# A change to a kernel

A Trainium2 kernel in Tile. Each change is traced through the code before it is run; then its result is given, and at the end why.

## The inputs

From the reference program:

~~~python
D_MODEL = 1024
BATCH = 1
SEQ = 256
DEPTH = 1
SSM_EXPAND = 2
SSM_D_INNER = SSM_EXPAND * D_MODEL
SSM_HEAD_DIM = 64
SSM_HEADS = SSM_D_INNER // SSM_HEAD_DIM
SSM_GROUPS = 4
SSM_HPG = SSM_HEADS // SSM_GROUPS
SSM_STATE = 128
SSM_CONV = 4
SSM_CHUNK = 128
SSM_CONV_DIM = SSM_D_INNER + 2 * SSM_GROUPS * SSM_STATE
NSA_HEADS = 16
NSA_HEAD_DIM = 64
NSA_WIDTH = NSA_HEADS * NSA_HEAD_DIM
NSA_KV_GROUPS = 2
NSA_HPG = NSA_HEADS // NSA_KV_GROUPS
NSA_KV_WIDTH = NSA_KV_GROUPS * NSA_HEAD_DIM
CMP_BLOCK = 32
CMP_STRIDE = 16
CMP_HIDDEN = 256
SEL_BLOCK = 64
SEL_TOPK = 4
WINDOW = 512
NSA_QBLOCK = 64
ROPE_THETA = 10000.0
MOE_GROUPS = 4
EXPERTS_PER_GROUP = 8
N_EXPERTS = MOE_GROUPS * EXPERTS_PER_GROUP
EXPERT_TOPK = 2
EXPERT_HIDDEN = 256
NORM_EPS = 1e-6
IN_SIZES = (SSM_D_INNER, SSM_CONV_DIM, SSM_HEADS, NSA_WIDTH, NSA_KV_WIDTH, NSA_KV_WIDTH, NSA_KV_WIDTH, NSA_KV_WIDTH, NSA_KV_WIDTH, NSA_KV_WIDTH, 3 * NSA_HEADS, D_MODEL, D_MODEL)
~~~

The reference program's inputs, by name, type and shape:

~~~text
x: float32 [1, 256, 1024]
c: float32 [1, 1024]
positions: int32 [1, 256]
w_ada: float32 [1, 1024, 6144]
b_ada: float32 [1, 6144]
norm1_g: float32 [1, 1024]
w_in: float32 [1, 1024, 9040]
conv_w: float32 [1, 4, 3072]
conv_b: float32 [1, 3072]
dt_bias: float32 [1, 32]
a_log: float32 [1, 32]
d_skip: float32 [1, 32]
ssm_norm_g: float32 [1, 2048]
w_ssm_out: float32 [1, 2048, 1024]
cmp_pe_k: float32 [1, 32, 64]
cmp_w1_k: float32 [1, 2048, 256]
cmp_w2_k: float32 [1, 256, 64]
cmp_pe_v: float32 [1, 32, 64]
cmp_w1_v: float32 [1, 2048, 256]
cmp_w2_v: float32 [1, 256, 64]
w_nsa_out: float32 [1, 1024, 1024]
w_o: float32 [1, 1024, 1024]
norm2_g: float32 [1, 1024]
w_router_group: float32 [1, 1024, 4]
b_router_group: float32 [1, 4]
w_router_expert: float32 [1, 1024, 32]
b_router_expert: float32 [1, 32]
w_exp_gate: float32 [1, 32, 1024, 256]
w_exp_up: float32 [1, 32, 1024, 256]
w_exp_down: float32 [1, 32, 256, 1024]
final_g: float32 [1024]
~~~

## The kernel

This version passes the check below. Parts that the changes do not touch are left out, as marked.

~~~python
from contextlib import ExitStack
from itertools import chain
import concourse.bass as bass
import concourse.tile as tile
from concourse import mybir
from concourse._compat import with_exitstack
F32 = mybir.dt.float32
F32R = mybir.dt.float32r
BF16 = mybir.dt.bfloat16
I32 = mybir.dt.int32
AF = mybir.ActivationFunctionType
OP = mybir.AluOpType
AX = mybir.AxisListType
PSUM = bass.MemoryType.PSUM
DRAM = bass.MemoryType.DRAM
D = 1024
# ... lines 17 to 21 left out
NE = 32
CAP = 32
NP0 = 12
NSLOT, NXTRA = 19, 4
WARM, WARMN = 1, 8
WN = 128
WARM0 = 6
WARM1 = 14
WARM2 = 1
# ... lines 31 to 48 left out
def R(ap):
    return ap.bitcast(F32R)
@with_exitstack
def tile_hybrid_block(ctx: ExitStack, tc: tile.TileContext, x, c, positions, w_ada, b_ada, norm1_g, w_in, conv_w,
                      conv_b, dt_bias, a_log, d_skip, ssm_norm_g, w_ssm_out, cmp_pe_k, cmp_w1_k, cmp_w2_k, cmp_pe_v,
                      cmp_w1_v, cmp_w2_v, w_nsa_out, w_o, norm2_g, w_router_group, b_router_group, w_router_expert,
                      b_router_expert, w_exp_gate, w_exp_up, w_exp_down, final_g, out, dbg=None):
    nc = tc.nc
    PE, V, A, G, SP = nc.tensor, nc.vector, nc.scalar, nc.gpsimd, nc.sync
# ... lines 58 to 60 left out
    psp = ctx.enter_context(tc.tile_pool(name="psp", bufs=1, space=PSUM))
# ... lines 62 to 64 left out
    csp = phase.enter_context(tc.tile_pool(name="csp", bufs=1))
    wk = phase.enter_context(tc.tile_pool(name="wk", bufs=1))
    def ps(b, name):
        return psp.tile([128, 512], F32, tag=f"b{b}", name=name)
    def work(shape, tag, name, bufs=1, dt=F32):
        return wk.tile(shape, dt, tag=tag, bufs=bufs, name=name)
    def const(shape, name, dt=F32):
        return csp.tile(shape, dt, name=name)
    def lasting(shape, name, dt=F32):
        return cst.tile(shape, dt, name=name)
    def stt(o, a, s, b, op0, op1):
        return V.scalar_tensor_tensor(o, a, s, b, op0=op0, op1=op1)
    def tt(o, a, b, op):
        return V.tensor_tensor(o, a, b, op=op)
    def ts(o, a, s1, op0, s2=None, op1=None):
        if op1 is None:
            return V.tensor_scalar(o, a, s1, None, op0=op0)
        return V.tensor_scalar(o, a, s1, s2, op0=op0, op1=op1)
    def warm(b, n):
        for _ in range(n):
            w = box["warm"]
            mm(b[:, 0:w.shape[1]], ident, w, True, True)
    def mm(o, l, r, start, stop):
        return PE.matmul(o, l, r, start=start, stop=stop)
    def dram(ap, off, dims):
        return bass.AP(tensor=ap.tensor, offset=ap.offset + off, ap=dims)
# ... lines 91 to 93 left out
    def mark(label):
        if "_marks" in dbg:
            dbg["_marks"].append((label, int(nc.get_next_instruction_name().split("-")[1])))
    free = [f"s{i}" for i in range(NSLOT)]
    tag_of, held, stream, box = {}, {}, [], {}
    st = {"keep": 0, "next": 0, "split": 0}
    def slot(name):
        tag = free.pop(0)
        tag_of[name] = tag
        return (big if tag[0] == "s" else box["xtra"]).tile([128, 2048], F32, tag=tag, name=name)
    def load_next():
        name, emit = stream[st["next"]]
        held[name] = slot(name)
# ... lines 107 to 114 left out
    def release(*names):
        for name in names:
            free.append(tag_of.pop(name))
            held.pop(name, None)
        pump()
# ... lines 120 to 124 left out
        def f(t):
            tv = t.rearrange("p (k n) -> p k n", k=8)
            for j in range(2):
                SP.dma_start(tv[:, :, j * 128:(j + 1) * 128],
                             dram(w_ada, j * 1024 + k * 128, [[6144, 128], [6144 * 128, 8], [1, 128]]))
        return f
    def ld(w, width, c0, n, k0=0, nk=8):
        def f(t):
            SP.dma_start(t[:, 0:nk * n].rearrange("p (k n) -> p k n", k=nk),
                         dram(w, c0 + k0 * 128 * width, [[width, 128], [width * 128, nk], [1, n]]))
        return f
    def ld_rows(w, e, pieces=1):
        def f(t):
            n = 2048 // pieces
            for j in range(pieces):
                SP.dma_start(t[:, j * n:(j + 1) * n], dram(w, e * D * 256 + j * n, [[2048, 128], [1, n]]))
# ... lines 141 to 144 left out
    for cb in range(4):
# ... lines 146 to 181 left out
    def split(src, shape, behind=None):
        h = wsp.tile([128, 1024], F32R, tag="wh", bufs=3, name="wh")[:, 0:shape[0] * shape[1]]
# ... lines 184 to 187 left out
            l = wsp.tile([128, 1024], F32R, tag="wl", bufs=2, name="wl")[:, 0:shape[0] * shape[1]]
        else:
            l = work([128, 1024], "wl3", "wl3", 1, F32R)[:, 0:shape[0] * shape[1]]
        hv, lv = (t.rearrange("p (a b) -> p a b", a=shape[0]) for t in (h, l))
# ... lines 192 to 201 left out
    X = slot("X")
    Xv = X.rearrange("p (t d) -> p t d", t=2)
# ... lines 204 to 211 left out
    ident = lasting([128, 128], "ident")
    G.affine_select(out=ident, in_=ones, pattern=[[1, 128]], compare_op=OP.is_equal, fill=0.0, base=0,
                    channel_multiplier=-1)
    box["warm"] = ident
    warm(ps(6, "warm"), WARM0)
# ... lines 217 to 219 left out
    G.affine_select(out=tri, in_=ones, pattern=[[1, 128]], compare_op=OP.is_ge, fill=0.0, base=0,
                    channel_multiplier=-1)
# ... lines 222 to 226 left out
    G.affine_select(out=maskn[:, 128:256], in_=maskn[:, 0:128], pattern=[[-1, 128]], compare_op=OP.is_ge, fill=BIG,
                    base=0, channel_multiplier=1)
    cval = const([128, 2, 16], "cval")
    G.memset(cval, 1.0)
    G.affine_select(out=cval, in_=cval, pattern=[[128, 2], [-16, 16]], compare_op=OP.is_ge, fill=0.0, base=-31,
                    channel_multiplier=1)
# ... lines 233 to 236 left out
    G.affine_select(out=rmask, in_=ones[:, 0:8], pattern=[[-16, 8]], compare_op=OP.is_ge, fill=0.0, base=0,
                    channel_multiplier=1)
    G.affine_select(out=rmask, in_=rmask, pattern=[[16, 8]], compare_op=OP.is_ge, fill=0.0, base=15,
                    channel_multiplier=-1)
# ... lines 241 to 246 left out
    iota64 = lasting([128, 64], "iota64")
    G.iota(iota64, pattern=[[1, 64]], base=-10000, channel_multiplier=0, allow_small_or_imprecise_dtypes=True)
    one16 = const([32, 1], "one16")
    G.affine_select(out=one16, in_=ones[0:32, 0:1], pattern=[[0, 1]], compare_op=OP.is_ge, fill=0.0, base=-16,
                    channel_multiplier=1)
    G.affine_select(out=one16, in_=one16, pattern=[[0, 1]], compare_op=OP.is_ge, fill=0.0, base=23,
                    channel_multiplier=-1)
    hpi = const([128, 1], "hpi")
    G.memset(hpi, HALF_PI)
    epsc = lasting([128, 1], "epsc")
    G.memset(epsc, EPS)
    b7 = ps(7, "cols1")
    PE.transpose(b7[:, 0:128], T1r, ident)
    box["warm"] = T1r
    warm(ps(6, "warm"), WARM1)
# ... lines 262 to 266 left out
    G.tensor_scalar(th, th, 0.5, 0.5, op0=OP.mult, op1=OP.add)
# ... lines 268 to 272 left out
        A.activation(o, ss, AF.Sqrt, bias=epsc, scale=1.0 / D)
# ... lines 274 to 436 left out
        A.activation(tn, q, AF.Tanh, scale=0.5)
        return q, tn
    def conv_silu(q, tn):
        G.tensor_tensor(tn, tn, q, op=OP.mult)
        G.tensor_tensor(q, tn, q, op=OP.add)
# ... lines 442 to 495 left out
    def weave(main, side, rate):
        acc = 0.0
        for _ in main:
# ... lines 499 to 531 left out
    for cb in range(4):
# ... lines 533 to 535 left out
    for _ in side:
# ... lines 537 to 539 left out
    QT = [slot("QTa"), slot("QTb")]
# ... lines 541 to 552 left out
    def side_rope():
# ... lines 554 to 567 left out
        A.activation(sink, ang, AF.Sin, scale=0.5)
        stt(ang, ang, -1.0, ang, OP.mult, OP.max)
        A.activation(cosk, ang, AF.Sin, bias=hpi, scale=-0.5)
# ... lines 571 to 576 left out
        def rope(o, a, lead, cos, sin, t):
            n = len(lead)
            cb, sb = (v[(slice(None),) + (None,) * n].to_broadcast([128, *lead, 32]) for v in (cos, sin))
# ... lines 580 to 658 left out
        A.activation(u_, u_, AF.Exp, scale=-1.0)
# ... lines 660 to 768 left out
        V.tensor_reduce(mc, PCf, axis=AX.X, op=OP.min)
        tt(PCf, PCf, mc[:, :, None].to_broadcast([128, 32, 16]), OP.subtract)
        A.activation(PCf, PCf, AF.Exp, scale=-1.0)
# ... lines 772 to 774 left out
        V.tensor_reduce(mc, PCf, axis=AX.X, op=OP.add)
# ... lines 776 to 787 left out
    def side_attn():
# ... lines 789 to 791 left out
        live = {}
        def scores(h):
            g = h // 8
            qv = R(QT[g]).rearrange("p (h t) -> p h t", h=8)[:, h % 8]
# ... lines 796 to 802 left out
            P = work([128, 768], "wA", f"P{h}", 4)
# ... lines 804 to 816 left out
        def weigh(h):
            P, sm, blk = live[h]
# ... lines 819 to 824 left out
        def turn(h):
            P = live[h][0]
            pa = ps(4, f"pa{h}")
            pb = ps(5, f"pb{h}")
            for s in range(2):
                PE.transpose(pa[:, s * 256:s * 256 + 128], P[:, s * 128:(s + 1) * 128], ident)
                PE.transpose(pa[:, s * 256 + 128:s * 256 + 256], P[:, 256 + s * 256:384 + s * 256], ident)
                PE.transpose(pb[:, s * 128:s * 128 + 128], P[:, 384 + s * 256:512 + s * 256], ident)
            A.activation(P[:, 0:512], pa, AF.Copy)
            V.tensor_copy(P[:, 512:768], pb[:, 0:256])
            live[h] = P
# ... lines 836 to 865 left out
    def ssd_norm(f):
# ... lines 867 to 869 left out
        A.activation(rh, rh, AF.Sqrt, bias=epsc[0:64], scale=1.0 / 512)
# ... lines 871 to 878 left out
        for j2 in range(2):
# ... lines 880 to 886 left out
            cs = slice(j2 * 1024, (j2 + 1) * 1024)
# ... lines 888 to 892 left out
    def side_ssd():
# ... lines 894 to 897 left out
        for g in range(4):
# ... lines 899 to 928 left out
            stt(cbm, b4[:, 0:256].rearrange("p (i t) -> p i t", i=2), 0.25,
                tri[:, None, :].to_broadcast([128, 2, 128]), OP.mult, OP.mult)
# ... lines 931 to 933 left out
            tt(we, acBv[:, 0, :, 127], acum[:, 0, g * 8:(g + 1) * 8], OP.subtract)
            A.activation(we, we, AF.Exp)
            A.activation(acB[:, 1024:2048], acB[:, 1024:2048], AF.Exp)
            for i in range(2):
                tt(XDv[:, i].rearrange("p (h d) -> p h d", h=8), bx[i].rearrange("p (h d) -> p h d", h=8),
                   hd[:, i, g * 8:(g + 1) * 8, None].to_broadcast([128, 8, 64]), OP.mult)
            yield
            XW = XD[:, 1024:1536]
            tt(XW.rearrange("p (h d) -> p h d", h=8), XDv[:, 0].rearrange("p (h d) -> p h d", h=8),
               we[:, :, None].to_broadcast([128, 8, 64]), OP.mult)
            b4 = ps(4, f"st{g}")
            mm(b4, bt, XW, True, True)
            tt(Ev[:, 0], Ev[:, 0], cbm[:, 0, None, :].to_broadcast([128, 8, 128]), OP.mult)
            ST = XD[:, 1536:2048]
            A.activation(ST, b4, AF.Copy)
            yield
            tt(Ev[:, 1], Ev[:, 1], cbm[:, 1, None, :].to_broadcast([128, 8, 128]), OP.mult)
            stt(acBv[:, 1], acBv[:, 1], 0.5, Bv[:, 4 + g, None, 128:256].to_broadcast([128, 8, 128]), OP.mult, OP.mult)
# ... lines 952 to 968 left out
            for jj in range(2):
                for j in range(2):
# ... lines 971 to 973 left out
                    stt(xs, xs, dcol[:, tl:tl + 1], by[jj][:, j * 256:(j + 1) * 256], OP.mult, OP.add)
                    stt(sz, xs, 0.5, sz, OP.mult, OP.mult)
# ... lines 976 to 983 left out
            A.activation(rs[32 * g:32 * g + 32], yb, AF.Copy)
            release(f"acB{g}", f"E{g}", f"XD{g}")
# ... lines 986 to 996 left out
    mark("xb")
# ... lines 998 to 1001 left out
    mark("z")
    SZ = box["SZ"] = [slot("SZa"), slot("SZb")]
    def z_evac(u, b):
        q = SZ[u // 4][:, (u % 4) * 512:(u % 4 + 1) * 512]
        A.activation(q, b, AF.Tanh, scale=0.5)
        stt(q, q, 1.0, b, OP.add, OP.mult)
    a2 = lasting([128, 32], "a2")
    sh2, sc2 = a2[:, 8:16], a2[:, 16:24]
    rw_ = lasting([128, 324], "rw")
    wrt, brt = rw_[:, 0:288].rearrange("p (k e) -> p k e", k=8), rw_[:, 288:324]
# ... lines 1012 to 1016 left out
    def router_weights():
        b = ps(7, "brow")
        for k in range(8):
            mm(b[:, 0:36], sh2[:, k:k + 1].to_broadcast([128, 128]), wrt[:, k], k == 0, k == 7)
        tt(brt, b[:, 0:36], brt, OP.add)
        tt(wrt, wrt, sc2[:, :, None].to_broadcast([128, 8, 36]), OP.mult)
    adR = drm.tile([4, 32, 128], F32, name="adR")
    adD = drm.tile([32, 128], F32, name="adD")
    def ada_use(n):
# ... lines 1026 to 1028 left out
        release(f"ad{j}{u}")
        rw = work([128, 256], "w1k", f"rwa{n}", 4)
        A.activation(rw, b[:, 0:256], AF.Copy)
        SP.dma_start(adR[:, 2 * n:2 * n + 2].rearrange("a r c -> a (r c)"), rw[0:128:32, :])
    def ada_out():
# ... lines 1034 to 1040 left out
        stt(aw[:, 0], aw[:, 0], one16, aw[:, 5], OP.add, OP.mult)
        A.dma_start(adD, aw[:, 0])
        b = ps(7, "adT")
        PE.transpose(b[:, 0:32], aw[:, 0], ident[0:32, 0:32])
# ... lines 1045 to 1048 left out
    for n, (nm, o) in enumerate(zga):
# ... lines 1050 to 1052 left out
        else:
            def ev(b, u=u, nm=nm[:2]):
                if u == 0:
                    box[nm] = slot(nm + "t")
# ... lines 1057 to 1060 left out
                A.activation(box[nm][:, u * 512:(u + 1) * 512], b, AF.Tanh, scale=0.5)
            items += fm_items(nm, ev)
            if nm == "ga3":
                items.append(((lambda: None), (lambda: release("HH", "HL")), None))
# ... lines 1065 to 1071 left out
    for u in range(4):
        def ev(b, u=u):
            q = slice(u * 512, (u + 1) * 512)
            TA = box["ga"]
            stt(TA[:, q], TA[:, q], 1.0, b, OP.add, OP.mult)
        items += fm_items(f"no{u}", ev, lambda: R(box["OH"]).rearrange("p (k t) -> p k t", k=8),
                          lambda: R(box["OL"]).rearrange("p (k t) -> p k t", k=8))
    items.append(((lambda: None), (lambda: release("OH", "OL")), None))
    hold = {}
    def yv(n, kh):
        return lambda: R(box[n][kh]).rearrange("p (k t) -> p k t", k=8)
    def so_items(u, kh):
        return fm_items(f"so{u}{kh}", lambda b: merge(u), yv("YH", kh), yv("YL", kh), bank=(7, 0, 1, 6)[u],
                        first=kh == 0, last=kh == 1, hold=hold.setdefault(u, {}))
    for u in range(3):
        items += so_items(u, 0)
    def bcast(o, r0, n):
        A.dma_start(o, bass.AP(tensor=adD.tensor, offset=adD.offset + r0 * 128, ap=[[0, 128], [1, n * 128]]))
    def turn_over():
        for _ in side:
            pass
        mark("so")
        phase.close()
        box["xtra"] = ctx.enter_context(tc.tile_pool(name="xtra", bufs=1))
        box["wk3"] = ctx.enter_context(tc.tile_pool(name="wk3", bufs=1))
        keep(1)
        free.extend(f"x{i}" for i in range(NXTRA))
        pump()
        G1 = box["G1"] = slot("G1")
        bcast(G1[:, 0:1024], 0, 8)
        one, tr, iotaG = G1[:, 1024:1152], G1[:, 1152:1280], G1[:, 1280:1296].rearrange("p (a b) -> p a b", a=2)
        ones2, triS = G1[:, 1296:1360].bitcast(BF16), G1[:, 1360:1424].bitcast(BF16)
        G.memset(one, 1.0)
        G.affine_select(out=tr, in_=one, pattern=[[1, 128]], compare_op=OP.is_gt, fill=0.0, base=0,
                        channel_multiplier=-1)
        G.tensor_copy(ones2, one)
        G.tensor_copy(triS, tr)
        G.iota(iotaG, pattern=[[0, 2], [1, 8]], base=-100, channel_multiplier=0,
               allow_small_or_imprecise_dtypes=True)
        low = G1[:, 1424:1488].rearrange("p (e j) -> p e j", e=8)
        G.affine_select(out=low, in_=one[:, 0:64].rearrange("p (e j) -> p e j", e=8), pattern=[[1, 8], [-1, 8]],
                        compare_op=OP.is_gt, fill=0.0, base=0, channel_multiplier=0)
        box.update(ones2=ones2, triS=triS, iotaG=iotaG, low=low)
    items.append(((lambda: None), turn_over, None))
    sq = lasting([128, 2, 2], "sq")
    def so_half():
        keep(3)
        release("YHa", "YLa")
        for n in ("MH", "ML", "GS"):
            box[n] = slot(n)
        keep(0)
        bcast(box["GS"], 8, 16)
    def merge(u):
        q, b, TG, TA, MH, ML = slice(u * 512, (u + 1) * 512), hold[u]["b"], *(box[n] for n in ("gs", "ga", "MH", "ML"))
        stt(TG[:, q], TG[:, q], 1.0, b, OP.add, OP.mult)
        tt(TA[:, q], TA[:, q], TG[:, q], OP.add)
        A.activation(R(MH)[:, q], TA[:, q], AF.Copy)
        tt(R(ML)[:, q], TA[:, q], MH[:, q], OP.subtract)
# ... lines 1130 to 1133 left out
    hb = {}
    def wo_items(kh, h):
        def piece(q):
            w = want(f"wo{kh}{h}").rearrange("p (k n) -> p k n", k=4)
            r = split(w[:, 2 * q:2 * q + 2], (2, 512))
            if q:
                release(f"wo{kh}{h}")
            return r
        def use(q, wh, wl):
            mhv, mlv = (R(box[n]).rearrange("p (k t) -> p k t", k=8) for n in ("MH", "ML"))
            for i in range(2):
                if kh == 0 and q == 0:
                    hb[i, h] = ps(2 + 2 * i + h, f"wo_p{i}{h}")
                t = slice(i * 128, i * 128 + 128)
                for kk in range(2):
                    k = kh * 4 + q * 2 + kk
                    mm(hb[i, h], mhv[:, k, t], wh[:, kk], k == 0, False)
                    mm(hb[i, h], mhv[:, k, t], wl[:, kk], False, False)
                    mm(hb[i, h], mlv[:, k, t], wh[:, kk], False, k == 7)
        return [((lambda q=q: piece(q)), (lambda a, b, q=q: use(q, a, b)), None) for q in range(2)]
    def wo_slots():
        keep(2)
        release("gst", "gat", "YHb", "YLb")
        box["HF"], box["HT"] = slot("HF"), slot("HT")
# ... lines 1158 to 1171 stand in the diff
            for j in range(4):
                PE.transpose(b[:, j * 128:(j + 1) * 128], Xv[:, i, h * 512 + j * 128:h * 512 + (j + 1) * 128], ident)
            o = HTv[:, 4 * h:4 * h + 4, i * 128:(i + 1) * 128]
            bv = b.rearrange("p (j t) -> p j t", j=4)
            if i:
                V.tensor_copy(o, bv)
            else:
                A.activation(o, bv, AF.Copy)
        for i in range(2):
            for k in range(4 * h, 4 * h + 4):
                mm(box["rout"][:, i * 36:(i + 1) * 36], HTv[:, k, i * 128:(i + 1) * 128], wrt[:, k],
                   i == 0 and k == 0, i == 1 and k == 7)
    for h in range(2):
        for kh in range(2):
            items += wo_items(kh, h)
            if h == kh == 0:
                items.insert(-1, ((lambda: None), wo_slots, None))
        items[-1] = (*items[-1][:2], (lambda h=h: residual(h)))
    weave(project(items), side, lambda: RATE_SSD if box.get("attn") else RATE_ATTN)
# ... lines 1191 to 1196 stand in the diff
    rt_at = [0]
    def rt(*shape):
        n = 1
        for k in shape:
            n *= k
        v = G1[:, rt_at[0]:rt_at[0] + n]
        rt_at[0] += n
        names = "abc"[:len(shape)]
        return v.rearrange(f"p ({' '.join(names)}) -> p {' '.join(names)}",
                           **dict(zip(names[1:], shape[1:]))) if len(shape) > 1 else v
    mark("router")
    v2 = const([128, 2], "v2")
    tt(v2, sq[:, :, 0], sq[:, :, 1], OP.add)
    r2 = const([128, 2], "r2")
# ... lines 1211 to 1217 stand in the diff
    box["warm"] = RL.rearrange("p i e -> p (i e)")
    warm(ps(4, "warmr"), WARM3)
    gl, le = RL[:, :, 0:4], RL[:, :, 4:36].rearrange("p i (g e) -> p i g e", g=4)
    gm, goh, giv = rt(2), rt(2, 4), rt(2)
    V.tensor_reduce(gm, gl, axis=AX.X, op=OP.max)
    for i in range(2):
        stt(goh[:, i], gl[:, i], gm[:, i:i + 1], iotaG[:, 0, 0:4], OP.is_equal, OP.mult)
    V.tensor_reduce(giv, goh, axis=AX.X, op=OP.min)
    tt(goh, iotaG[:, :, 0:4], giv[:, :, None].to_broadcast([128, 2, 4]), OP.is_equal)
    lsel = rt(2, 32).rearrange("p i (g e) -> p i g e", g=4)
    tt(lsel, le, goh[:, :, :, None].to_broadcast([128, 2, 4, 8]), OP.mult)
    leg = rt(2, 8)
    V.tensor_reduce(leg, lsel.rearrange("p i g e -> p i e g"), axis=AX.X, op=OP.add)
    more, same, rank = rt(2, 64), rt(2, 64), rt(2, 8)
    s8 = rt(2, 8)
    for i in range(2):
        vj, ve = leg[:, i, None, :].to_broadcast([128, 8, 8]), leg[:, i, :, None].to_broadcast([128, 8, 8])
        mi, si = (t[:, i].rearrange("p (e j) -> p e j", e=8) for t in (more, same))
        tt(si, vj, ve, OP.is_equal)
        tt(mi, vj, ve, OP.is_gt)
        tt(si, si, low, OP.mult)
        tt(mi, mi, si, OP.add)
        V.tensor_reduce(rank[:, i], mi, axis=AX.X, op=OP.add)
    ts(s8, rank, 1.5, OP.is_lt)
    sel = rt(32).bitcast(BF16)
    selv = sel.rearrange("p (i g e) -> p i g e", i=2, g=4)
    tt(selv, goh[:, :, :, None].to_broadcast([128, 2, 4, 8]), s8[:, :, None, :].to_broadcast([128, 2, 4, 8]), OP.mult)
    b = ps(7, "pos")
    mm(b[:, 0:64], triS, sel, True, False)
    mm(b[:, 32:64], ones2, sel[:, 0:32], False, False)
    mm(b[:, 64:96], ones2, sel[:, 0:32], False, False)
    mm(b[:, 64:96], ones2, sel[:, 32:64], False, True)
    vp = const([128, 2, 32], "vp")
    stt(vp, sel.rearrange("p (i e) -> p i e", i=2), -10000.0, b[:, 0:64].rearrange("p (i e) -> p i e", i=2), OP.mult, OP.add)
    mark("router2")
    keep(0)
    mark("experts")
    acc = {(i, h): ps(i * 2 + h, f"moe{i}{h}") for i in range(2) for h in range(2)}
    B4, B5, B6, B7 = (ps(n, f"moe{n}") for n in range(4, 8))
# ... lines 1257 to 1460 stand in the diff
    oh1, oh2, m1, m2, e2 = rt(2, 8), rt(2, 8), rt(2), rt(2), rt(2)
    ts(oh1, rank, 0.0, OP.is_equal)
    V.tensor_reduce(m1, leg, axis=AX.X, op=OP.max)
    stt(leg, oh1, -BIG, leg, OP.mult, OP.add)
    V.tensor_reduce(m2, leg, axis=AX.X, op=OP.max)
    ts(oh2, rank, 1.0, OP.is_equal)
    tt(e2, m2, m1, OP.subtract)
    A.activation(e2, e2, AF.Exp)
    V.tensor_reduce(gs_, ge, axis=AX.X, op=OP.add)
# ... lines 1470 to 1475 stand in the diff
    tt(oh2, oh2, w2_[:, :, None].to_broadcast([128, 2, 8]), OP.mult)
    tt(s8, oh1, oh2, OP.add)
    comb = const([128, 2, 32], "comb")
# ... lines 1479 to 1520 stand in the diff
    OUv, SJv = (t.rearrange("p (t d) -> p t d", t=2) for t in (OU, SJ))
    sf, vf, rf = carve(rw_[:, 256:264], (2, 2), (2,), (2,))
    for i in range(2):
        for h in range(2):
            cs = slice(h * 512, (h + 1) * 512)
            if h and not i:
                V.tensor_copy(SJv[:, i, cs], acc[i, h])
                V.tensor_tensor_reduce(out=OUv[:, i, cs], in0=SJv[:, i, cs], in1=SJv[:, i, cs], scale=1.0, scalar=0.0,
                                       op0=OP.mult, op1=OP.add, accum_out=sf[:, i, h:h + 1])
            else:
                A.activation(SJv[:, i, cs], acc[i, h], AF.Square, accum_out=sf[:, i, h:h + 1])
    tt(vf, sf[:, :, 0], sf[:, :, 1], OP.add)
    rsqrt(rf, vf, 2, "rf")
    for i in range(2):
        for h in range(2):
            cs = slice(h * 512, (h + 1) * 512)
            stt(OUv[:, i, cs], acc[i, h], rf[:, i:i + 1], FG[:, cs], OP.mult, OP.mult)
            (A if h else SP).dma_start(out[0, i * 128:i * 128 + 128, cs], OUv[:, i, cs])
_INS = ['x', 'c', 'positions', 'w_ada', 'b_ada', 'norm1_g', 'w_in', 'conv_w', 'conv_b', 'dt_bias', 'a_log', 'd_skip',
        'ssm_norm_g', 'w_ssm_out', 'cmp_pe_k', 'cmp_w1_k', 'cmp_w2_k', 'cmp_pe_v', 'cmp_w1_v', 'cmp_w2_v', 'w_nsa_out',
        'w_o', 'norm2_g', 'w_router_group', 'b_router_group', 'w_router_expert', 'b_router_expert', 'w_exp_gate',
        'w_exp_up', 'w_exp_down', 'final_g']
_OUTS = [((1, 256, 1024), 'float32')]
def kernel(**inputs):
# ... lines 1545 to 1551 left out
    for name in _INS:
        a = _np.ascontiguousarray(inputs[name])
        arrays[f"in_{name}_dram"] = a
        args.append(nc.dram_tensor(f"in_{name}_dram", a.shape, _mybir.dt.from_np(a.dtype), kind="ExternalInput").ap())
    for i, (shape, dtype) in enumerate(_OUTS):
        dt = _mybir.dt.from_np(_np.dtype(dtype))
        args.append(nc.dram_tensor(f"out_{i}_dram", shape, dt, kind="ExternalOutput").ap())
# ... lines 1559 to 1563 left out
~~~

## The check

Each version is built for the chip and then run in the instruction-level simulator with its race detector on. The run must end, and the outputs must be finite and agree with the reference within bounds. A version can fail by a data race, a semaphore race, a deadlock, NaN or inf, wrong values, a read of memory that it has not written, or a refusal by the build. The simulator fills memory that was never written with NaN and refuses most reads of bytes that still belong to an earlier tile. Tile gives a tile its slot at its first write; tiles of one tag take their slots in the order in which the code first writes them, while other ready work may be reordered; a deadlock over slots is found when the kernel is built. The race detector takes semaphore waits and drains, with what follows from them, as order. Queue order serves between TensorE's matmuls and transposes, except in the row-tile case below; on another engine it does not order a compute instruction's write after an earlier compute instruction's read, whatever the distance. It also counts as data races, when nothing orders them, two engines on one PSUM bank and 32-partition quadrant, reads included; two matmuls from different row tiles of one tiling mode into one bank and quadrant; and two Pool instructions in which different Q7 cores both read or both write the same 16 partitions, the cores being counted from each operand's start partition. A wait on an engine's compute instruction covers its earlier compute instructions. Most reads of SBUF or PSUM bytes last written under another tensor's name are refused, padding included.

## Change 1, to the kernel above

~~~diff
--- before.py
+++ after.py
@@ -1158,14 +1158,16 @@
         keep(0)
     def residual(h):
         cs = slice(h * 512, (h + 1) * 512)
-        HFv = box["HF"].rearrange("p (t d) -> p t d", t=2)
+        HFk = box["HF"].rearrange("p (t k q) -> p t k q", t=2, k=8)
         HTv = box["HT"].rearrange("p (k t) -> p k t", k=8)
         for i in range(2):
-            stt(HFv[:, i, cs], hb[i, h], 0.5, box["G1"][:, cs], OP.mult, OP.mult)
-            tt(Xv[:, i, cs], Xv[:, i, cs], HFv[:, i, cs], OP.add)
+            stt(hb[i, h], hb[i, h], 0.5, box["G1"][:, cs], OP.mult, OP.mult)
+            tt(Xv[:, i, cs], Xv[:, i, cs], hb[i, h], OP.add)
         for i in range(2):
             A.activation(hb[i, h], Xv[:, i, cs], AF.Square, accum_out=sq[:, i, h:h + 1])
-            G.tensor_tensor(HFv[:, i, cs], Xv[:, i, cs], box["GS"][:, 1024 + h * 512:1536 + h * 512], op=OP.mult)
+            G.tensor_tensor(HFk[:, i, :, h * 64:(h + 1) * 64].rearrange("p k q -> p q k"),
+                            Xv[:, i, cs].rearrange("p (q k) -> p q k", k=8),
+                            box["GS"][:, 1024 + h * 512:1536 + h * 512].rearrange("p (q k) -> p q k", k=8), op=OP.mult)
             if h == 0 and i == 0:
                 box["rout"] = ps(0, "rout")
             b = ps(6 + i, f"ht{h}{i}")
@@ -1191,6 +1193,7 @@
     dump("mh", box["MH"])
     dump("h", X)
     HFv = box["HF"].rearrange("p (t d) -> p t d", t=2)
+    HFk = box["HF"].rearrange("p (t k q) -> p t k q", t=2, k=8)
     release("MH", "ML")
     csp = box["wk3"]
     GS, G1, ones2, triS, iotaG, low = (box[n] for n in ("GS", "G1", "ones2", "triS", "iotaG", "low"))
@@ -1211,7 +1214,7 @@
     rsqrt(r2, v2, 2, "r2")
     for i in range(2):
         A.activation(HFv[:, i], HFv[:, i], AF.Identity, scale=r2[:, i:i + 1])
-        G.tensor_tensor(HFv[:, i], HFv[:, i], GS[:, 0:1024], op=OP.add)
+        G.tensor_tensor(HFk[:, i], HFk[:, i], GS[:, 0:1024].rearrange("p (q k) -> p k q", k=8), op=OP.add)
     RL = rt(2, 36)
     for i in range(2):
         stt(RL[:, i], box["rout"][:, i * 36:(i + 1) * 36], r2[:, i:i + 1], brt, OP.mult, OP.add)
@@ -1257,204 +1260,75 @@
     for i in range(2):
         for h in range(2):
             mm(acc[i, h], ident, Xv[:, i, h * 512:(h + 1) * 512], True, False)
-    release("X")
     def carve(t, *shapes):
         at, r = 0, []
         for sh in shapes:
             n = 1
             for k in sh:
                 n *= k
-            v, names = t[:, at:at + n], "abcd"[:len(sh)]
+            v, names = t[:, at:at + n], "abcde"[:len(sh)]
             at += n
             r.append(v.rearrange(f"p ({' '.join(names)}) -> p {' '.join(names)}",
                                  **dict(zip(names[1:], sh[1:]))) if len(sh) > 1 else v)
         return r
     def wtile(tag, name):
         return wsp.tile([128, 1024], F32, tag=tag, bufs={"wh": 3, "wl": 2}[tag], name=name)
-    (XG,) = carve(wtile("wh", "XG"), (1024,))
-    g2, DD = carve(wtile("wh", "DD"), (512,), (2, 2, 2, 64))
-    xo, ddo, ho = carve(wtile("wh", "xo"), (512,), (2, 2, 64), (256,))
-    (Y,) = carve(wtile("wl", "Y"), (2, 512))
-    DT0, DT1, DTo = carve(wtile("wl", "DT"), (256,), (256,), (256,))
-    (hp,) = carve(rw_, (256,))
-    hTp = csp.tile([128, 2, 64], F32, name="hT")
-    hTo = xo[:, 0:128].rearrange("p (m s) -> p m s", m=2)
-    def gather(o, dd, banks, name):
-        mark("x_gather" + name)
-        n = o.shape[1] // 8
-        per = 512 // n
-        for c in range(8 // per):
-            b = banks[c]
-            for j in range(per):
-                for i in range(2):
-                    q = b[:, j * n:(j + 1) * n]
-                    if len(dd[i].shape) == 3:
-                        q = q.rearrange("p (a s) -> p a s", a=dd[i].shape[1])
-                    k = c * per + j
-                    mm(q, HFv[:, i, k:D:8], dd[i], j == 0 and i == 0, j == per - 1 and i == 1)
-            if c:
-                V.tensor_copy(o[:, c * 512:(c + 1) * 512], b)
-            else:
-                A.activation(o[:, c * 512:(c + 1) * 512], b, AF.Copy)
-    box["warm"] = box["HF"][:, 0:WN]
-    class Rows:
-        def __init__(self, tag, parts, dd, xg, tiles, bup, bdn):
-            self.tag, self.parts, self.dd, self.xg, self.bup, self.bdn = tag, parts, dd, xg, bup, bdn
-            self.last = tag == "p15"
-            self.DT, self.ws, self.h, self.hT, self.Y = tiles
-        def where(self, b):
-            mark("x_where" + self.tag)
-            for i in range(2):
-                PE.transpose(b[:, i * 128:(i + 1) * 128], self.dd[i], ident)
-            n0, n = self.parts[0][0], len(self.parts)
-            for i in range(2):
-                mm(b[:, 256:256 + n], self.dd[i], comb[:, i, n0:n0 + n], i == 0, i == 1)
-            A.activation(R(self.DT), b[:, 0:256], AF.Copy)
-            for n, (e, r0, nr) in enumerate(self.parts):
-                ts(self.ws[64 + r0:64 + r0 + nr], b[64 + r0:64 + r0 + nr, 256 + n:257 + n], 0.5, OP.mult)
-        def up(self, parts=None):
-            mark("x_up" + self.tag)
-            h, parts = self.h, parts or self.parts
-            bg = bu = self.bup
-            if self.last and parts[0][0] == NE - 1:
-                bg, bu = B5, B7
-            ku = [(k, u) for k in range(8) for u in range(2)]
-            if self.last:
-                ku.sort(key=lambda t: t[1])
-            for n, (k, u) in enumerate(ku):
-                if bu is B7 and self.last and n >= WARMN and n % 2 == 0:
-                    warm(B6, WARM)
-                for e, r0, nr in parts:
-                    mm((bg, bu)[u][64 * u + r0:64 * u + r0 + nr, 0:256], self.xg(k)[:, r0:r0 + nr],
-                       held[f"{'gu'[u]}{e}"][:, k * 256:(k + 1) * 256], k == 0, k == 7)
-            r0, nr = parts[0][1], sum(p[2] for p in parts)
-            gr, ur = slice(r0, r0 + nr), slice(64 + r0, 64 + r0 + nr)
-            A.activation(h[gr], bg[gr, 0:256], AF.Tanh, scale=0.5)
-            stt(h[ur], h[gr], 1.0, bg[gr, 0:256], OP.add, OP.mult)
-            if self.last:
-                ts(h[ur], h[ur], self.ws[ur], OP.mult)
-                tt(h[ur], h[ur], bu[ur, 0:256], OP.mult)
-            else:
-                stt(h[ur], h[ur], self.ws[ur], bu[ur, 0:256], OP.mult, OP.mult)
-        def down(self):
-            mark("x_down" + self.tag)
-            b, hT = self.bdn, self.hT
-            if self.last:
-                warm(B6, WARM2)
-            for m in range(2):
-                PE.transpose(b[:, m * 64:(m + 1) * 64], self.h[64:128, m:256:2], ident[64:128, 64:128])
-            V.tensor_copy(hT.rearrange("p m s -> p (m s)"), b[:, 0:128])
-            if self.last:
-                warm(B6, WARM2)
-            for m in range(2):
-                for (e, r0, nr) in self.parts:
-                    for hh in range(2):
-                        mm(b[64 * hh + r0:64 * hh + r0 + nr, :], hT[:, m, r0:r0 + nr],
-                           held[f"d{e}"][:, m * 1024 + hh * 512:m * 1024 + hh * 512 + 512], m == 0, m == 1)
-        def result(self):
-            b, Y = self.bdn, self.Y
-            tt(b, b, g2, OP.mult)
-            A.activation(R(Y[:, 0]), b, AF.Copy)
-            tt(R(Y[:, 1]), b, Y[:, 0], OP.subtract)
-        def scatter(self):
-            mark("x_scatter" + self.tag)
-            for i in range(2):
-                for hh in range(2):
-                    q = slice(64 * hh, 64 * hh + 64)
-                    for l in range(2):
-                        mm(acc[i, hh], R(self.DT[q, i * 128:(i + 1) * 128]), R(self.Y[q, l]), False,
-                           self.last and l == 1)
+    free.insert(0, tag_of.pop("X"))
+    XG = slot("XG")[:, 0:2048]
+    XGv = XG.rearrange("p (k a s r) -> p k a s r", k=8, a=2, s=2)
+    (DD,) = carve(wtile("wh", "DD"), (2, 2, 2, 2, 64))
+    DTs = carve(wtile("wh", "DT"), (2, 256), (2, 256))
+    g2, hp = carve(wtile("wh", "g2"), (512,), (2, 256))
+    Ys = [carve(wtile("wl", f"Y{n}"), (2, 512))[0] for n in range(2)]
+    (hT,) = carve(rw_, (2, 2, 64))
+    wss = [const([128, 2], f"ws{i}") for i in range(2)]
+    PEng, DENG = mybir.EngineType.PE, mybir.EngineType.DVE
     for hh in range(2):
         A.dma_start(g2[64 * hh:64 * hh + 64], bass.AP(tensor=adD.tensor, offset=adD.offset + (24 + 4 * hh) * 128,
                                                       ap=[[0, 64], [1, 512]]))
-    DTs, wss = (DT0, DT1), [const([128, 1], f"ws{i}") for i in range(2)]
-    pairs = {}
-    def quad(q):
-        XGv = XG.rearrange("p (k n) -> p k n", k=8)
-        def hot(a):
-            for i in range(2):
+    ctx.enter_context(tc.manual_schedule())
+    cnt = b[:, 64:96]
+    vpp = vp.rearrange("p i (a b) -> p i a b", b=2)
+    vE = const([128, 2, 16], "vE")
+    def onehots(q):
+        for i in range(2):
+            for a in range(2):
                 e0 = 4 * q + 2 * a
-                tt(DD[:, i, a].rearrange("p u (e s) -> p u e s", e=2),
+                tt(DD[:, i, a, 0].rearrange("p u (e r) -> p u e r", e=2),
                    vp[:, i, None, e0:e0 + 2, None].to_broadcast([128, 2, 2, 32]),
                    iota64[:, None, None, 0:32].to_broadcast([128, 2, 2, 32]), OP.is_equal)
-        def rows_of(a, xg):
-            e0, p = 4 * q + 2 * a, 2 * q + a
-            pairs[p] = Rows(f"p{p}", [(e0, 0, 32), (e0 + 1, 32, 32)],
-                            [DD[:, i, a].rearrange("p u s -> p (u s)") for i in range(2)], xg,
-                            (DTs[p % 2], wss[p % 2], hp, hTp, Y), B4, B5)
-        for a in range(2):
-            hot(a)
-            rows_of(a, lambda k, a=a: XGv[:, k, a * 64:(a + 1) * 64])
-        gather(XG, [DD[:, i, :, 0] for i in range(2)], (B6, B5 if q else B7), f"q{q}")
-    def pair(p, ov=(), before=None):
-        def also():
-            for _ in ov:
-                break
-        if before:
-            before()
-        also()
-        if p == 15:
-            pairs[15].up(pairs[15].parts[0:1])
-            also()
-            if not before:
-                pairs[14].scatter()
-            pairs[15].up(pairs[15].parts[1:2])
-            for _ in ov:
-                pass
-            yield
-        pairs[p].up()
-        also()
-        also()
-        yield
-        if p and not before:
-            pairs[p - 1].scatter()
-        also()
-        pairs[p].down()
-        also()
-        pairs[p].result()
-        yield
-    vb = const([128, 2], "vb")
-    ot = DTo, const([128, 1], "wso"), ho, hTo, Y
-    xov = xo.rearrange("p (k n) -> p k n", k=8)
-    def overflow(e, level):
-        ts(vb, vp[:, :, e], float(CAP + 64 * level), OP.subtract)
-        for i in range(2):
-            tt(ddo[:, i], vb[:, i:i + 1, None].to_broadcast([128, 2, 64]), iota64[:, None, :].to_broadcast([128, 2, 64]),
-               OP.is_equal)
-        yield
-        gather(xo, [ddo[:, i, 0] for i in range(2)], (B6,), f"o{e}_{level}")
-        r = Rows(f"o{e}_{level}", [(e, 0, 64)], [ddo[:, i].rearrange("p u s -> p (u s)") for i in range(2)],
-                 lambda k: xov[:, k], ot, B7, B7)
-        r.where(B7)
-        yield
-        r.up()
-        yield
-        r.down()
-        r.result()
-        yield
-        r.scatter()
-        yield
-    def levels(e, rc, level):
-        with tc.If(rc > CAP + 64 * level):
-            for _ in overflow(e, level):
-                pass
-            if level < 3:
-                levels(e, rc, level + 1)
-    def general(p):
-        for e in (2 * p, 2 * p + 1):
-            rc = nc.values_load(cnt[0:1, e:e + 1], engines=ENGINES, min_val=0, max_val=256)
-            levels(e, rc, 0)
-    ENGINES = (mybir.EngineType.PE, mybir.EngineType.DVE, mybir.EngineType.Activation)
-    quad(0)
-    cnt = const([128, 32], "cnt", I32)
-    V.tensor_copy(cnt, b[:, 64:96])
-    over = rt(2, 32)
-    ts(over[:, 0], b[:, 64:96], float(CAP), OP.is_gt)
-    ts(over[:, 1], b[:, 64:96], float(CAP + 64), OP.is_gt, 4.0, OP.mult)
-    tt(over[:, 0], over[:, 0], over[:, 1], OP.add)
-    ov2 = over[:, 0].rearrange("p (a b) -> p a b", b=2)
-    code, now = const([128, 16], "code", I32), const([1, 1], "now")
-    stt(code, ov2[:, :, 1], 2.0, ov2[:, :, 0], OP.mult, OP.add)
+            tt(DD[:, i, :, 1], vE[:, i, 2 * q:2 * q + 2, None, None].to_broadcast([128, 2, 2, 64]),
+               iota64[:, None, None, :].to_broadcast([128, 2, 2, 64]), OP.is_equal)
+    q_ = rt(32)
+    qv = q_.rearrange("p (a b) -> p a b", b=2)
+    ch = rt(16)
+    dv = rt(2, 16)
+    ts(q_, cnt, float(CAP), OP.is_gt)
+    stt(ch, qv[:, :, 0], 0.0, qv[:, :, 1], OP.is_equal, OP.mult)
+    tt(dv, vpp[:, :, :, 1], vpp[:, :, :, 0], OP.subtract)
+    tt(dv, dv, ch[:, None, :].to_broadcast([128, 2, 16]), OP.mult)
+    stt(vE, vpp[:, :, :, 0], -float(CAP), dv, OP.add, OP.add)
+    onehots(0)
+    def gather(bank, DDq, c, n):
+        per = 512 // n
+        for j in range(per):
+            k = c * per + j
+            for i in range(2):
+                o = bank[:, j * n:(j + 1) * n]
+                if len(DDq[i].shape) == 3:
+                    o = o.rearrange("p (a r) -> p a r", r=DDq[i].shape[2])
+                mm(o, HFk[:, i, k], DDq[i], j == 0 and i == 0, j == per - 1 and i == 1)
+    def xg_copy(c, bank):
+        if c % 2:
+            V.tensor_copy(XG[:, c * 512:(c + 1) * 512], bank)
+        else:
+            A.activation(XG[:, c * 512:(c + 1) * 512], bank, AF.Copy)
+    named = [DD[:, i, :, :, 0].rearrange("p a s r -> p (a s) r") for i in range(2)]
+    for c, bank in enumerate((B4, B5, B6, B7)):
+        gather(bank, named, c, 256)
+        xg_copy(c, bank)
+    code = const([128, 16], "code", I32)
+    stt(code, ch, 2.0, qv[:, :, 0], OP.mult, OP.add)
     ge, gs_ = rt(2, 4), rt(2)
     tt(ge, gl, gm[:, :, None].to_broadcast([128, 2, 4]), OP.subtract)
     A.activation(ge, ge, AF.Exp)
@@ -1470,6 +1344,7 @@
     w1_ = rt(2)
     w2_ = rt(2)
     stt(w1_, e2, 1.0, gs_, OP.add, OP.mult)
+    ts(w1_, w1_, 2.0, OP.mult)
     V.reciprocal(w1_, w1_)
     tt(w2_, w1_, e2, OP.mult)
     tt(oh1, oh1, w1_[:, :, None].to_broadcast([128, 2, 8]), OP.mult)
@@ -1479,42 +1354,211 @@
     combv = comb.rearrange("p i (g e) -> p i g e", g=4)
     tt(combv, goh[:, :, :, None].to_broadcast([128, 2, 4, 8]), s8[:, :, None, :].to_broadcast([128, 2, 4, 8]), OP.mult)
     dump("comb", comb.rearrange("p i e -> p (i e)"))
+    combp = comb.rearrange("p i (a b) -> p i a b", b=2)
+    cE = const([128, 2, 16], "cE")
+    tt(dv, combp[:, :, :, 1], ch[:, None, :].to_broadcast([128, 2, 16]), OP.mult)
+    ts(ch, ch, 0.0, OP.is_equal)
+    tt(cE, combp[:, :, :, 0], ch[:, None, :].to_broadcast([128, 2, 16]), OP.mult)
+    tt(cE, cE, dv, OP.add)
+    class Pair:
+        def __init__(self, p):
+            self.p, self.q, self.a = p, p // 2, p % 2
+            self.es = (2 * p, 2 * p + 1)
+            self.DT, self.ws, self.last = DTs[p % 2], wss[p % 2], p == 15
+        def dd(self, i, s):
+            return DD[:, i, self.a, s].rearrange("p u r -> p (u r)")
+        def where(self):
+            mark(f"x_where{self.p}")
+            for s in range(2):
+                for i in range(2):
+                    PE.transpose(B5[:, (s * 2 + i) * 128:(s * 2 + i + 1) * 128],
+                                 self.dd(i, s), ident)
+            A.activation(R(self.DT.rearrange("p s t -> p (s t)")), B5, AF.Copy)
+        def weights(self, b, at):
+            for i in range(2):
+                mm(b[:, at:at + 2], self.dd(i, 0),
+                   comb[:, i, 2 * self.p:2 * self.p + 2], i == 0, False)
+            for i in range(2):
+                mm(b[:, at + 2:at + 3], self.dd(i, 1),
+                   cE[:, i, self.p:self.p + 1], False, i == 1)
+            for j in range(2):
+                r = slice(64 + 32 * j, 96 + 32 * j)
+                V.tensor_copy(self.ws[r, 0:1], b[r, at + j:at + j + 1])
+            V.tensor_copy(self.ws[64:128, 1:2], b[64:128, at + 2:at + 3])
+        def up(self, js=(0, 1)):
+            mark(f"x_up{self.p}")
+            for k in range(8):
+                for u in range(2):
+                    for j in js:
+                        r0 = 64 * u + 32 * j
+                        mm(B4[r0:r0 + 32, 0:256], XGv[:, k, self.a, 0, 32 * j:32 * j + 32],
+                           held[f"{'gu'[u]}{self.es[j]}"][:, k * 256:(k + 1) * 256], k == 0, k == 7)
+        def either(self, f):
+            rv = nc.values_load(code[0:1, self.p:self.p + 1], engines=(PEng,), min_val=0, max_val=2)
+            with tc.If(rv > 0):
+                with tc.If(rv < 2) as c:
+                    f(self.es[0])
+                with c.Else():
+                    f(self.es[1])
+        def up_others(self):
+            def f(e):
+                for k in range(8):
+                    for u in range(2):
+                        mm(B4[64 * u:64 * u + 64, 256:512], XGv[:, k, self.a, 1],
+                           held[f"{'gu'[u]}{e}"][:, k * 256:(k + 1) * 256], k == 0, k == 7)
+            self.either(f)
+        def act(self):
+            f = hp.rearrange("p s n -> p (s n)")
+            A.activation(f[0:64], B4[0:64], AF.Tanh, scale=0.5)
+            stt(f[64:128], f[0:64], 1.0, B4[0:64], OP.add, OP.mult)
+            for s in range(2):
+                stt(hp[64:128, s], hp[64:128, s], self.ws[64:128, s:s + 1], B4[64:128, s * 256:(s + 1) * 256], OP.mult,
+                    OP.mult)
+        def turn(self):
+            for s in range(2):
+                for m in range(2):
+                    PE.transpose(B4[:, (s * 2 + m) * 64:(s * 2 + m + 1) * 64], hp[64:128, s, m:256:2],
+                                 ident[64:128, 64:128])
+        def turned(self):
+            V.tensor_copy(hT.rearrange("p s m r -> p (s m r)"), B4[:, 0:256])
+        def down(self, js=(0, 1)):
+            mark(f"x_down{self.p}")
+            for m in range(2):
+                for j in js:
+                    for hh in range(2):
+                        mm(B6[64 * hh + 32 * j:64 * hh + 32 * j + 32, :], hT[:, 0, m, 32 * j:32 * j + 32],
+                           held[f"d{self.es[j]}"][:, m * 1024 + hh * 512:m * 1024 + hh * 512 + 512], m == 0, m == 1)
+        def down_others(self):
+            def f(e):
+                for m in range(2):
+                    for hh in range(2):
+                        mm(B7[64 * hh:64 * hh + 64, :], hT[:, 1, m],
+                           held[f"d{e}"][:, m * 1024 + hh * 512:m * 1024 + hh * 512 + 512], m == 0, m == 1)
+            self.either(f)
+        def result(self):
+            for s, bank in enumerate((B6, B7)):
+                tt(Ys[s][:, 1], bank, g2, OP.mult)
+                A.activation(R(Ys[s][:, 0]), Ys[s][:, 1], AF.Copy)
+                (V if self.last else G).tensor_tensor(R(Ys[s][:, 1]), Ys[s][:, 1], Ys[s][:, 0], op=OP.subtract)
+        def scatter(self):
+            mark(f"x_scatter{self.p}")
+            for s in range(2):
+                for i in range(2):
+                    for l in range(2):
+                        for hh in range(2):
+                            q = slice(64 * hh, 64 * hh + 64)
+                            mm(acc[i, hh], R(self.DT[q, s, i * 128:(i + 1) * 128]), R(Ys[s][q, l]), False,
+                               self.last and s == 1 and l == 1)
+    vG = const([128, 2, 32], "vG")
+    more_ = const([128, 32], "more", I32)
+    any_ = const([128, 1], "any", I32)
+    def left():
+        cov, lv, t = rt(32), rt(32), rt(32)
+        covv = cov.rearrange("p (a b) -> p a b", b=2)
+        V.memset(cov, float(CAP + 64))
+        ts(covv[:, :, 1], qv[:, :, 0], -64.0, OP.mult, float(CAP + 64), OP.add)
+        tt(vG, vp, cov[:, None, :].to_broadcast([128, 2, 32]), OP.subtract)
+        tt(cov, cnt, cov, OP.subtract)
+        ts(lv, cov, 0.0, OP.is_gt)
+        for n in (64.0, 128.0, 192.0):
+            stt(lv, cov, n, lv, OP.is_gt, OP.add)
+        V.tensor_copy(more_, lv)
+        V.tensor_reduce(t[:, 0:1], lv, axis=AX.X, op=OP.max)
+        V.tensor_copy(any_, t[:, 0:1])
+    def general():
+        FG_, FU, FD, FX = (slot(f"F{n}") for n in "gudx")
+        cb, vb, wsF = const([128, 2], "cb"), const([128, 2], "vb"), const([128, 1], "wsF")
+        xf, df = FX[:, 0:512], FX[:, 512:768].rearrange("p (i u r) -> p i u r", i=2, u=2)
+        yf, DTf = Ys[0], DTs[0][:, 0]
+        ra = nc.values_load(any_[0:1, 0:1], min_val=0, max_val=4)
+        with tc.If(ra > 0):
+            with tc.For_i(0, NE) as e:
+                rn = nc.values_load(more_[0:1, bass.ds(e, 1)], min_val=0, max_val=4)
+                with tc.If(rn > 0):
+                    V.tensor_copy(cb, comb[:, :, bass.ds(e, 1)].rearrange("p i o -> p (i o)"))
+                    V.tensor_copy(vb, vG[:, :, bass.ds(e, 1)].rearrange("p i o -> p (i o)"))
+                    for t, w in ((FG_, w_exp_gate), (FU, w_exp_up), (FD, w_exp_down)):
+                        A.dma_start(t, w[0, bass.ds(e, 1)].rearrange("e (p k) n -> (e p) (k n)",
+                                                                     p=128))
+                    with tc.For_i(0, rn) as _:
+                        for i in range(2):
+                            ts(df[:, i], iota64[:, None, :].to_broadcast([128, 2, 64]), vb[:, i:i + 1], OP.is_equal)
+                        gather(B6, [df[:, i, 0] for i in range(2)], 0, 64)
+                        V.tensor_copy(xf, B6)
+                        for i in range(2):
+                            PE.transpose(B5[:, i * 128:(i + 1) * 128], df[:, i].rearrange("p u r -> p (u r)"), ident)
+                        A.activation(R(DTf), B5[:, 0:256], AF.Copy)
+                        for i in range(2):
+                            mm(B7[:, 0:1], df[:, i].rearrange("p u r -> p (u r)"), cb[:, i:i + 1], i == 0, i == 1)
+                        V.tensor_copy(wsF[64:128], B7[64:128, 0:1])
+                        for k in range(8):
+                            for u, t in enumerate((FG_, FU)):
+                                mm(B4[64 * u:64 * u + 64, 0:256], xf[:, k * 64:(k + 1) * 64],
+                                   t[:, k * 256:(k + 1) * 256], k == 0, k == 7)
+                        A.activation(hp[0:64, 0], B4[0:64, 0:256], AF.Tanh, scale=0.5)
+                        stt(hp[64:128, 0], hp[0:64, 0], 1.0, B4[0:64, 0:256], OP.add, OP.mult)
+                        stt(hp[64:128, 0], hp[64:128, 0], wsF[64:128], B4[64:128, 0:256], OP.mult, OP.mult)
+                        for m in range(2):
+                            PE.transpose(B5[:, m * 64:(m + 1) * 64], hp[64:128, 0, m:256:2], ident[64:128, 64:128])
+                        V.tensor_copy(hT[:, 0].rearrange("p m r -> p (m r)"), B5[:, 0:128])
+                        for m in range(2):
+                            for hh in range(2):
+                                mm(B6[64 * hh:64 * hh + 64, :], hT[:, 0, m],
+                                   FD[:, m * 1024 + hh * 512:m * 1024 + hh * 512 + 512], m == 0, m == 1)
+                        tt(B6, B6, g2, OP.mult)
+                        A.activation(R(yf[:, 0]), B6, AF.Copy)
+                        tt(R(yf[:, 1]), B6, yf[:, 0], OP.subtract)
+                        for i in range(2):
+                            for l in range(2):
+                                for hh in range(2):
+                                    r = slice(64 * hh, 64 * hh + 64)
+                                    mm(acc[i, hh], R(DTf[r, i * 128:(i + 1) * 128]), R(yf[r, l]), False, False)
+                        ts(vb, vb, 64.0, OP.subtract)
+        release("Fg", "Fu", "Fd", "Fx")
+    pairs = [Pair(p) for p in range(16)]
+    pairs[0].where()
+    pairs[0].weights(B4, 256)
+    left()
     release("HT", "GS", "G1")
-    V.tensor_copy(now.bitcast(I32), code[0:1, 0:1])
-    pairs[0].where(B5)
     for p in range(16):
-        def whole(p=p):
-            if p:
-                pairs[p - 1].scatter()
-            general(p)
-        ways = [pair(p), pair(p, overflow(2 * p, 0)), pair(p, overflow(2 * p + 1, 0)), pair(p, before=whole)]
-        rv = nc.values_load(now.bitcast(I32), engines=ENGINES, min_val=0, max_val=15)
-        for part in range(2 if p < 15 else 1):
-            with tc.If(rv < 1) as c0:
-                next(ways[0])
-            with c0.Else():
-                with tc.If(rv < 2) as c1:
-                    next(ways[1])
-                with c1.Else():
-                    with tc.If(rv < 3) as c2:
-                        next(ways[2])
-                    with c2.Else():
-                        next(ways[3])
-            if p < 15:
-                mark(f"x_release{p}")
-                release(*(f"{n}{e}" for e in (2 * p, 2 * p + 1) for n in ("d" if part else "gu")))
-            if p < 15 and not part:
-                G.tensor_copy(now, hp[64:65, 0:1])
-                G.tensor_copy(now.bitcast(I32), code[0:1, p + 1:p + 2])
-            if p % 2 and p < 15 and not part:
-                quad(p // 2 + 1)
+        P, prev = pairs[p], pairs[p - 1] if p else None
+        nxt = pairs[p + 1] if p < 15 else None
+        if p == 15:
+            general()
+        P.up()
+        P.up_others()
         if p < 15:
-            pairs[p + 1].where(B7 if p % 2 else B6)
+            release(*(f"{n}{e}" for e in P.es for n in "gu"))
+        P.act()
+        if prev and p < 15:
+            prev.scatter()
+        if nxt:
+            nxt.where()
+        more = P.a and nxt
+        if more:
+            for c, bank in enumerate((B6, B7)):
+                gather(bank, named, c, 256)
+                xg_copy(c, bank)
+        P.turn()
+        P.turned()
+        if nxt:
+            nxt.weights(B4, 256)
+        if not P.a and P.q < 7:
+            onehots(P.q + 1)
+        if more:
+            for c, bank in enumerate((B6, B7), 2):
+                gather(bank, named, c, 256)
+                xg_copy(c, bank)
+        P.down()
+        P.down_others()
+        if p < 15:
+            release(*(f"d{e}" for e in P.es))
+        P.result()
+        if p == 14:
+            P.scatter()
     FG = slot("FG")
     A.dma_start(FG[:, 0:1024], dram(final_g, 0, [[0, 128], [1, 1024]]))
-    A.activation(vb[0:1, 0:1], hp[32:33, 0:1], AF.Sqrt, scale=0.0, bias=epsc[0:1])
-    pairs[15].down()
-    pairs[15].result()
+    A.activation(wss[0][0:1, 0:1], hp[32:33, 0, 0:1], AF.Sqrt, scale=0.0, bias=epsc[0:1])
     pairs[15].scatter()
     mark("last")
     OU, SJ = slot("OU"), slot("SJ")
~~~

### Trace

**Step 1. Inventory, in diff order.**
- `residual`: the product goes back to PSUM `hb[i, h]` (banks 2 to 5), then into X. HF is written by Pool in k-major layout through `HFk`.
- After the items: a new view `HFk`, with the GS addition done through it.
- X: `release("X")` becomes `free.insert(0, tag_of.pop("X"))` and `slot("XG")`.
- Tiles: DD, DT and g2/hp on tag `wh`; Y0 and Y1 on `wl`; hT in `rw_`; new ws constants.
- `ctx.enter_context(tc.manual_schedule())`.
- `cnt = b[:, 64:96]` is now a PSUM view of "pos", tag b7. The SBUF constant `cnt` and its copy are removed.
- `onehots` writes DD; `gather` and `xg_copy` use banks 4 to 7. `w1_` is doubled before its reciprocal. cE is new.
- `Pair`, `left`, `general` and the new pair loop replace `Rows`, `quad`, `pair` and `overflow`.

**Step 2. The layout of HF.** Does the k-major form still match the weights? `ld_rows` gives partition q 2048 contiguous values, which are d-rows 8q..8q+7. The old lhsT was `HFv[:, i, k:D:8]`. In the new code, for h=1, the source `"p (q k)"` covers d=512..1023, so q=64..127, and the destination is `h * 64:(h + 1) * 64`. Then `HFk[:, i, k]` holds d=8q+k, the same columns. GS is viewed `"p (q k) -> p k q"`, which agrees. The operands are all SBUF, so Pool may take them.

**Step 3. PSUM in `residual`.** `stt(hb[i, h], hb[i, h], 0.5, G1...)` has one PSUM input, and `tt(Xv, Xv, hb)` has one too. Both write fp32. The later `A.activation(hb...)` overwrites a tracked tile. This is legal.

**Step 4. Shapes.** DD is 2·2·2·2·64 = 1024. `DD[:, i, :, :, 0]` has strides a=256 and s=128, so `(a s)` merges to 4×64. `gather` with n=256 has per=2, and c=0..3 gives k=0..7. XG holds 8·256=2048. DTs are 2·512, g2 plus hp is 1024, hT is 256 of the 324 columns of `rw_`. Tag `wh` has three tiles for three buffers and `wl` two for two. Everything fits.

**Step 5. X's slot.** XG is first written by `xg_copy(0)`. The reads of X by `mm(acc[i, h], ident, Xv...)` come earlier in the text and do not depend on XG. No cycle arises here.

**Step 6. Bank 7 and `cnt`.** Who reads "pos", and when is "moe7" first written? In the printed order:
- `b = ps(7, "pos")` is written by four matmuls and read by `stt(vp, ...)`;
- `B7 = ps(n, "moe7")` is on the same tag, in a pool with `bufs=1`;
- `cnt = b[:, 64:96]` copies nothing; `ts(q_, cnt, float(CAP), OP.is_gt)` reads it;
- the loop over `(B4, B5, B6, B7)` reaches c=3: `gather(B7, named, 3, 256)` makes the first write to moe7, and `xg_copy(3, B7)` reads it on VectorE, since c is odd;
- after the first `where` and `weights`, `left()` runs `tt(cov, cnt, cov, OP.subtract)`, another read of "pos".

No later line rebinds `cnt` or the outer `b`; the `b` in `weights` is a parameter. The read in `left` is therefore of the old tenant of bank 7, placed after the new tenant's first write.

**Step 7. Does reordering rescue it?** The earlier version had the same textual shape: `quad(0)` gathered into B7 before `V.tensor_copy(cnt, b[:, 64:96])`. That worked because the copy was ready work which could move ahead of the blocked B7 write. Here `tc.manual_schedule()` stands before the gather into B7 and both reads of `cnt`. Its body is not printed; its name, and a pair loop with interleaving written out by hand, point to the written order being kept. In that order the cycle is:
- the matmul into moe7 needs bank 7, whose release depends on every accessor of "pos", including the subtraction in `left`;
- that subtraction is on VectorE behind `xg_copy(3, B7)`;
- the copy needs the matmul into moe7.

No schedule in written order satisfies this. It would be found at the build as a slot deadlock.

**Step 8. Stale halves when no expert overflows.** For code 0, `up_others` and `down_others` are skipped. B4[:, 256:512] and B7 then hold finite gather data. ws column 1 and DT s=1 come from `vE = vp_even - 32`; a selected token at rank below 32 falls below the iota range, so the one-hots are zero. Zero times finite is harmless.

**Step 9. Written bits.** `weights`: the i=0 matmul on columns 256:258 clears the bank's bits in all four quadrants and the i=1 matmul accumulates. Column 258 then has a clear bit, so it overwrites and next accumulates. `up_others` starts only after `up` has finished its groups. The `down` pieces use distinct quadrants of B6. This is sound.

**Step 10. DT, DD and Y reuse.** At p, `prev.scatter()` precedes `nxt.where()`, which rewrites DTs[(p-1)%2]. At p=0 there is no prev. At p=14, 13 is scattered before DTs[1] is rewritten, then 14 scatters itself. At p=15, `general` uses DTs[0] and Ys[0], both finished. `onehots(q+1)` follows `nxt.where` and `nxt.weights` of the old quad. Tile tracks these.

**Step 11. Scale and slots.** Doubling `w1_` before the reciprocal supplies the 0.5 once applied in `where`, and `w2_` follows from `w1_`. `general` takes four slots at p=15, when six weight tiles and a few others are held out of 23, and `left` runs before G1 is released. Whether the builder takes the dynamic loops with these slices is not settled by printed lines.

**Step 12. Weighing.** The strongest finding is the late read of `cnt` from bank 7 under a manual schedule. It does not depend on the data and would arise at the build. If the schedule mode did not hold order, the read could be hoisted as before; if it did not hold releases, it would read another tile's bytes. The forecast is a slot deadlock found by the build.

Verdict before the run: it deadlocks (chance of passing: 14 in 100).

### Result

The version deadlocked.

~~~text
DeadlockException: Deadlock detected!
Tile g7_5404 (needed by I-5405, InstDMACopy from kernel.py::140) is waiting for a slot of tag 'x3' of pool 'xtra' (bufs=1); all of that tag's slots are held by G1_4722.
Tile moe7_5299 (needed by I-5343, InstMatmult from kernel.py::88) is waiting for a slot of tag 'b7' of pool 'psp' (bufs=1); all of that tag's slots are held by pos_5285.
If the tiles on a line above must be live at the same time, raise bufs= for their tag or give some of them another tag.
  line 1603, in kernel: with _tile.TileContext(nc) as tc:
~~~

## Trying a fix

Step 6 and step 7 found it: `moe7_5299`, needed by matmul I-5343, waits for `b7`, held by `pos_5285` until `left` reads `cnt`. The line for `g7_5404` follows, since `left` also keeps `G1_4722` on `x3`. An SBUF copy of the counts must precede the gather into `B7`.

~~~diff
--- before.py
+++ after.py
@@ -1288,5 +1288,6 @@
                                                       ap=[[0, 64], [1, 512]]))
     ctx.enter_context(tc.manual_schedule())
-    cnt = b[:, 64:96]
+    cnt = rt(32)
+    V.tensor_copy(cnt, b[:, 64:96])
     vpp = vp.rearrange("p i (a b) -> p i a b", b=2)
     vE = const([128, 2, 16], "vE")
~~~

The copy is the last reader of "pos" and stands before `gather(B7, named, 3, 256)`, so bank 7 frees in written order; `left` then runs and `G1` can be released. `rt` takes 32 more columns of `G1`, whose area below 1024 is roughly 750 columns full by a count that guesses some left-out lines. Both uses of `cnt` precede that release. The remaining risk is a fault that the deadlock hid, in the dynamic loops of `general` or the skipped branches. Chance of passing: 66 in 100.

The patched version was refused by the build.

~~~text
DOES NOT COMPILE: [INTERNAL_ERROR] [NCC_INLA001] Unhandled exception with message: === BIR verification failed ===
Reason: Instruction output is consumed by FP32r matmult I-5644 but is not rounded to FP32r
Instruction: I-5550
Opcode: TensorTensor
Instruction Source: (TensorTensor: I-5550)Source Kernel "kernel:"File "kernel.py",line 78
Output index: 0
Argument AP:
Access Pattern: [[1024,128],[1,512]]
Offset: 512
Memory Location: {Y0_5308}@SB<0,186720>(128x4096)#Internal DebugInfo: <Y0_5308||[128, 1024]>
~~~

### A second try, on top of the first

The first fault is gone: the deadlock is no longer reported, and another fault that it hid now shows. I-5550 is a `tt` (line 78) that writes `Y0_5308` at offset 512, 512 elements wide. That is `tt(Ys[s][:, 1], bank, g2, OP.mult)` in `result`, an unrounded product. FP32r matmul I-5644, likely the one in `scatter`, reads the same tile through `R(Ys[s][q, l])`. The subtraction later rewrites that half through `R`, yet the build still counts I-5550 as its producer. The change set this off by parking the product in the half it then overwrites. Rounding the product itself would discard the low part. The repair has to park it where no FP32r matmul reads. `hp` has 2·256 = 512 SBUF columns, is free after `turn`, and keeps the subtraction on Pool. Both `Ys` tiles are cured by the one loop; `general` already parks its product in `B6`.

~~~diff
--- before.py
+++ after.py
@@ -1438,8 +1438,9 @@
             self.either(f)
         def result(self):
+            f = hp.rearrange("p s n -> p (s n)")
             for s, bank in enumerate((B6, B7)):
-                tt(Ys[s][:, 1], bank, g2, OP.mult)
-                A.activation(R(Ys[s][:, 0]), Ys[s][:, 1], AF.Copy)
-                (V if self.last else G).tensor_tensor(R(Ys[s][:, 1]), Ys[s][:, 1], Ys[s][:, 0], op=OP.subtract)
+                tt(f, bank, g2, OP.mult)
+                A.activation(R(Ys[s][:, 0]), f, AF.Copy)
+                (V if self.last else G).tensor_tensor(R(Ys[s][:, 1]), f, Ys[s][:, 0], op=OP.subtract)
         def scatter(self):
             mark(f"x_scatter{self.p}")
~~~

Every write to a `Ys` tile now goes through `R`, and `hp` feeds only plain fp32 transposes, so the reported producer disappears. `turn` has read `hp` before `result` overwrites it, and `act` rewrites it for the next pair; Tile orders both, as well as the second product behind the first subtraction. No space is added. Remaining risks are the build's view of a Pool output as FP32r, and faults in `general` that earlier refusals hid. Chance of passing: 66 in 100.

The patched version passed the check.

The run confirms both repairs together, for the check and not on a chip; the count copy was tested alone only as far as the deadlock. The patch cures both faults. For the second, the matmul's operand was already the rounded difference before the repair; what changes is that the build no longer finds a plain write in that half. It gives up the separate parking places: the second product in `hp` must wait for the first subtraction. "`hp` feeds only plain fp32 transposes" is false: `act` and `general` also read it in `stt`, the late `AF.Sqrt` reads `hp[32:33, 0, 0:1]`, and `result` now reads the product there. None of these is an FP32r matmul. The count of `G1` needed no guess: the printed `rt` calls take 712 columns, and 744 with the copy. No further place to mend shows.

## Why change 1 failed

Two rules decide the case.

A tile takes its slot at its first write, and with `bufs=1` the slot must first be freed by the last use of the tile before it. That comes from the checker's rules. A view such as `cnt = b[:, 64:96]` prolongs the old tile's life to the view's last read, while a copy ends it at the copy.

The first kernel also wrote B7, in `quad(0)`, above its last reads of "pos". No manual schedule stood there, so those reads could likely be moved ahead.

The second rule comes from the build's message: as it puts it for this `TensorTensor`, an output consumed by an FP32r matmul must be rounded to FP32r by the instruction that writes it. The refusal and the pass bear out that a later rounded write over the same half does not excuse an earlier plain one. Before the change `result` kept the product in the PSUM bank, by `tt(b, b, g2, OP.mult)`, and wrote both halves of Y through `R`, so no plain product stood in Y.

On a chip. The build stops while the instructions are being ordered, so no program exists and nothing reaches a chip.

The trace in hindsight. The forecast of a slot deadlock was right. Steps 6 and 7 decided it, and they hold: c=3 is odd, so the copy out of B7 does go to VectorE.

Step 7 rested on a guess about `tc.manual_schedule()`, whose body is not printed; the deadlock bears the guess out. The trace did not foresee the second line, g7 waiting for x3, though step 11 noted that `left` runs before G1 is released.

It also missed the fault behind the deadlock. Step 10 looked at the reuse of Y between pairs, but not at whether each write to Y was rounded. Step 8 calls all of `B4[:, 256:512]` gather data, but `weights` has put its sums in columns 256 to 258; they are finite too, so its conclusion stands. The patched version keeps the dynamic loops, so the doubt of step 11, whether the builder takes them, is settled for this check.

To carry over. When a change replaces a copy of a PSUM result by a view and fixes the written order, find the view's last read, inside later-called functions too, and check that, with `bufs=1`, it waits for nothing behind the next first write under that tag; a place before that write is safe. When it parks an intermediate value in a tile that an FP32r matmul reads, check that each write to that tile is rounded, even one that is overwritten later.
